# A change to a kernel

A Trainium2 kernel in raw Bass. Each change is traced through the code before it is run; then its result is given, and at the end why.

## The inputs

From the reference program:

~~~python
D_MODEL = 1024
BATCH = 1
SEQ = 512
DEPTH = 2
CHUNK = 64
N_META = 16
PAD_FRONT = 128 - N_META
Q_BLOCK = 128
NORM_EPS = 1e-6
NEG_INF = -1e30
A_HEADS = 8
A_DIM = 64
IDX_HEADS = 8
IDX_DIM = 64
IDX_SCALE = (IDX_DIM ** -0.5) * (IDX_HEADS ** -0.5)
TOPK_MAX = 256
B_HEADS = 4
B_DK = 64
B_DV = 128
GLA_GATE_RANK = 16
GLA_TAU = 16.0
C_HEADS = 4
C_DK = 64
C_DV = 128
ROPE_BASE = 10000.0
D_HEADS = 8
D_DIM = 64
REL_BUCKETS = 32
REL_MAX_DIST = 128
SPLIT_AB = (A_HEADS * A_DIM, A_HEADS * A_DIM, A_HEADS * A_DIM, A_HEADS * A_DIM,
            IDX_HEADS * IDX_DIM, IDX_DIM, IDX_HEADS,
            B_HEADS * B_DK, B_HEADS * B_DK, B_HEADS * B_DV, B_HEADS * B_DV, GLA_GATE_RANK)
SPLIT_CD = (C_HEADS * C_DK, C_HEADS * C_DK, C_HEADS * C_DV, C_HEADS * C_DV,
            D_HEADS * D_DIM, D_HEADS * D_DIM, D_HEADS * D_DIM, D_HEADS * D_DIM)
W_AB = sum(SPLIT_AB)
W_CD = sum(SPLIT_CD)
MIX_AB = A_HEADS * A_DIM + B_HEADS * B_DV
N_EVEN = (DEPTH + 1) // 2
def setup_inputs(seed=0):
    out = dict(first_inputs(seed))
    for name, value in second_inputs(seed + 1).items():
        if name != "x":
            out[name + "_2"] = value
    return out
def setup_inputs(seed=0):
    import zlib
    import numpy as np
    out = dict(_drawn_inputs(seed))
    spreads = {}
    factors = {'rel_bias': 6.849,
     'a_q_a_norm_2': 8.0,
     'a_kv_a_norm_2': 6.006,
     'a_q_head_norm_2': 8.0,
     'a_k_head_norm_2': 8.0,
     'ffn2_norm_2': 8.0,
     'a_pool_scale_2': 7.666}
    for name, (base, spread) in spreads.items():
        noise = np.random.default_rng([zlib.crc32(name.encode()), seed]).standard_normal(out[name].shape)
        drawn = base * np.exp(spread * noise) if base else spread * noise
        out[name] = __import__('jax').numpy.asarray(drawn.astype(out[name].dtype))
    for name, factor in factors.items():
        out[name] = (out[name] * factor).astype(out[name].dtype)
    return out
~~~

## The kernel

This version passes the check below. Parts that the changes do not touch are left out, as marked.

~~~python
import numpy as np
import concourse.bass as bass
from concourse import mybir
from contextlib import ExitStack
F32 = mybir.dt.float32
F32R = mybir.dt.float32r
BF16 = mybir.dt.bfloat16
ALU = mybir.AluOpType
ACT = mybir.ActivationFunctionType
AX = mybir.AxisListType
P = 128
D = 1024
KT = D // P
SEQ = 512
META = 16
# ... lines 16 to 30 left out
LH = 4
# ... lines 32 to 45 left out
def shape_constants():
    out = {}
    p = np.arange(P)
    out["ident"] = np.eye(P)
# ... lines 50 to 63 left out
    lg = np.log(1.0 - 2.0 ** (-5.0 - np.arange(LH)))
    out["decay"] = np.concatenate([np.where(same, np.exp(lg[h] * np.maximum(c - s, 0)), 0.0) for h in range(LH)], 1)
    out["chunk_tri"] = np.concatenate([same * 1.0] * 2, 1)
    i = np.arange(CH)
    out["xi"] = np.concatenate([np.exp(lg[2 * q + p // HD][:, None] * (i + 1)[None, :]) for q in range(2)], 1)
    out["zeta"] = np.stack([np.exp(lg[h] * (CH - 1 - p % CH)) for h in range(LH)], 1)
    out["zeta_meta"] = np.stack([np.exp(lg[h] * (META - 1 - np.minimum(p, META - 1))) for h in range(LH)], 1)
    out["chunk_decay"] = np.stack([np.exp(lg[2 * q + p // HD] * CH) for q in range(2)], 1)
# ... lines 72 to 114 left out
        self.weight, self.rows, self.cols, self.evac, self.form, self.bank = weight, rows, cols, evac, form, bank
# ... lines 116 to 213 left out
def program(nc, inp, const_in, buckets_in, out, bias_line):
    ctx = ExitStack()
    sems = {}
    def S(name):
        if name not in sems:
            sems[name] = ctx.enter_context(nc.semaphore(name))
        return sems[name]
    ps = ctx.enter_context(nc.psum_tensor("ps", [P, 8, 512], F32))
# ... lines 222 to 228 left out
    XA, XB = 16512, 20736
# ... lines 230 to 238 left out
    ident = const("ident")
# ... lines 240 to 248 left out
    agT = at("agT", 34096, [P, 4, T])
# ... lines 250 to 279 left out
    weighed = at("weighed", XA, [P, 512])
    factors = at("factors", XA + 512, [P, 512])
    bm = at("bm", 17536, [P, 2, T])
    mx = at("mx", 37552, [P, 2 + 2 * HEADS, 1])
    lg = at("lg", 41840, [P, 2, T])
    pt_first = at("pt_first", 42896, [P, 2, 5 * P])
    pt = at("pt", XB, [P, 4, 5 * P])
# ... lines 287 to 327 left out
    both = at("both", 29744, [P, SEQ])
# ... lines 329 to 477 left out
        for x, bank in enumerate((0, 1, 0)):
# ... lines 479 to 564 left out
        bank = bank_of(blk.unit0 + i)
# ... lines 566 to 737 left out
        if m >= 2:
            act.wait_ge(S("square_added"), n - 1)
        nc.scalar.activation(tmp[:, m % 2, 0:SEQ], lat_src(m), ACT.Square).then_inc(S("square"), 1)
    def lat_dve(dve, m):
        n = tiles_before["qlat"][1] + m
        dve.wait_ge(S("norm_high"), n + 1)
        nc.vector.scalar_tensor_tensor(out=latl[:, m, :], in0=lat_src(m), scalar=lat_gain(m), in1=lath[:, m, :].bitcast(F32), op0=ALU.mult,
                                       op1=ALU.subtract).then_inc(S("norm_low"), 1)
        dve.wait_ge(S("square"), n + 1)
        acc = lat_squares[:, m // 3, :]
        if m in (0, 3):
            nc.vector.tensor_copy(acc, tmp[:, m % 2, 0:SEQ]).then_inc(S("square_added"), 1)
        else:
            dve.wait_ge(S("square_added"), n)
            nc.vector.tensor_tensor(acc, acc, tmp[:, m % 2, 0:SEQ], ALU.add).then_inc(S("square_added"), 1)
    def lat_sum_pe(pe):
        pe.wait_ge(S("square_added"), tiles_before["kvlat"][1] + 2)
        for which in range(2):
            for t in range(NT):
                last = nc.tensor.matmul(ps[:, 4, which * NT + t:which * NT + t + 1], lat_squares[:, which, t * P:(t + 1) * P], const("minus_one", 0, 1),
                                        start=True, stop=True)
            last.then_inc(S("norm_summed"), 1)
    def lat_root_act(act):
        act.wait_ge(S("norm_summed"), tiles_before["kvlat"][0] + 1)
        for which, n in ((0, 3 * P), (1, 2 * P)):
            nc.scalar.activation(rl[:, which * NT:(which + 1) * NT], ps[:, 4, which * NT:(which + 1) * NT], ACT.Sqrt, scale=-1.0 / n,
                                 bias=EPS).then_inc(S("norm_root"), 1)
    def lat_scale_dve(dve):
        dve.wait_ge(S("norm_root"), roots_before["kvlat"] + 1)
        nc.vector.reciprocal(rl[:, :], rl[:, :]).then_inc(S("parts_ready"), 1)
    def lat_ready(pe, m0):
        n = tiles_before["qlat"][1] + m0
        return lambda k: pe.wait_ge(S("norm_low"), n + k + 1)
    def chain_of(*gens):
        for g in gens:
            yield from g
    chain = {}
    def step(eng, ins):
        key = "dve_step" if eng is dve_e[0] else "act_step" if eng is act_e[0] else "pool_step"
        chain[key] = chain.get(key, 0) + 1
        ins.then_inc(S(key), 1)
        eng.wait_ge(S(key), chain[key])
    dve_e, act_e, pe_e = [None], [None], [None]
    def tri_const(kind):
        return (lambda p_: const("chunk_tri")) if kind == "gla" else (lambda p_: const("decay", 256 * p_, 256))
    def gate_dve(dve, tag, i, src, gate, tile0, tile, off=0):
        gate_mul(dve, tag, i, src, gate, tile, off)
        gate_low(dve, tag, i, tile0, tile, off)
    def gate_mul(dve, tag, i, src, gate, tile, off=0):
        c0, n = token_tile(tile)
        c0 -= off
        dve.wait_ge(S(tag + "_turned"), i + 1)
        if i >= 2:
            dve.wait_ge(S(tag + "_mix_low"), i - 1)
        t4 = tmp[:, i % 2, 0:4 * n].rearrange("p (q c) -> p q c", q=4)
        s4 = src.rearrange("p (q c) -> p q c", q=4)[:, :, 0:n]
        if gate is None:
            ins = nc.vector.tensor_copy(t4, s4)
        else:
            ins = nc.vector.tensor_tensor(t4, s4, gate[:, :, c0:c0 + n], ALU.mult)
        ins.then_inc(S(tag + "_gated"), 1)
    def gate_low(dve, tag, i, tile0, tile, off=0):
        c0, n = token_tile(tile)
        c0 -= off
        t4 = tmp[:, i % 2, 0:4 * n].rearrange("p (q c) -> p q c", q=4)
        hi, lo = mixparts[tag](tile0)
        dve.wait_ge(S(tag + "_mix_high"), i + 1)
        nc.vector.tensor_tensor(lo[:, :, c0:c0 + n], t4, hi[:, :, c0:c0 + n].bitcast(F32), ALU.subtract).then_inc(S(tag + "_mix_low"), 1)
    def gate_act(act, tag, i, tile0, tile, off=0):
        c0, n = token_tile(tile)
        c0 -= off
        act.wait_ge(S(tag + "_gated"), i + 1)
        t4 = tmp[:, i % 2, 0:4 * n].rearrange("p (q c) -> p q c", q=4)
        nc.scalar.activation(mixparts[tag](tile0)[0][:, :, c0:c0 + n], t4, ACT.Copy).then_inc(S(tag + "_mix_high"), 1)
    class Soft:
        def __init__(self, tag, tiles, q, k, v, width, scale, bias, off, lg, pt, weighed, factors, mx, gate, tile0, meta, banks, fill=None, between=None,
                     gate_ready=None, spare=None, one_bank=False, negated=False, pairs=False):
            self.tag, self.tiles, self.q, self.k, self.v = tag, tiles, q, k, v
            self.width, self.scale, self.bias, self.off, self.lg, self.pt = width, scale, bias, off, lg, pt
            self.weighed, self.factors, self.mx, self.gate, self.tile0, self.meta = weighed, factors, mx, gate, tile0, meta
# ... lines 818 to 823 stand in the diff
        def probs(self, i):
            return pt_first[:, i % 2, :] if i < self.skip else self.pt[:, i % 4, :]
        def probs_free(self, i):
            return i - 1 if i < self.skip else i - 3
        def sums(self, ti):
            return 2 + HEADS * (ti % 2)
        def tail_slots(self, ti):
            c0, n = token_tile(self.tiles[ti])
            return c0 - self.off, n
        def parts(self, i):
            return 1 if self.one_bank or self.width(self.steps[i][0]) <= 512 else 2
        def score_bank(self, i):
            if self.one_bank:
                return self.score_at[i % len(self.score_at)]
            if self.parts(i) == 1:
                return self.score_at[0] + i % 2
            return self.score_at[i % 2]
        def flat(self, i):
            s0 = self.score_bank(i)
            return ps[:, s0:s0 + self.parts(i), :].rearrange("p b c -> p (b c)")
        def scores_free(self, i):
            if self.one_bank:
                return i + 1 - len(self.score_at)
            return i - i % 2
    def soft_pe(pe, A, ready):
        tg = A.tag
        ready(pe)
        N = len(A.steps)
        def scores(i):
            t, h = A.steps[i]
            c0, n = token_tile(t)
            c0 -= A.off
            parts = A.parts(i)
            w = A.width(t)
            if A.scores_free(i) > 0:
                pe.wait_ge(S(tg + "_logits"), A.scores_free(i))
            if A.spare:
                A.spare(i)
            for x in range(parts):
                for y in range(2 if A.pairs else 1):
                    last = nc.tensor.matmul(ps[0:n, A.score_bank(i + y) + x, 0:min(w - 512 * x, 512)], A.q(h + y, c0, n), A.k(h + y, 512 * x, min(w - 512 * x, 512)),
                                            start=True, stop=True)
                    if x == parts - 1:
                        last.then_inc(S(tg + "_scores"), 1)
        def turn(i):
            t, h = A.steps[i]
            c0, n = token_tile(t)
            pe.wait_ge(S(tg + "_exp"), i + 1)
            if i >= len(A.turn_at) + A.skip:
# ... lines 873 to 882 stand in the diff
            last.then_inc(S(tg + "_probs_turned"), 1)
        def values(i):
            t, h = A.steps[i]
            c0, n = token_tile(t)
            ti, p_ = i // HEADS, h // 2
            if i + 1 >= A.skip:
# ... lines 889 to 896 stand in the diff
                for y in range(2):
                    last = nc.tensor.matmul(ps[y * HD:(y + 1) * HD, A.out_at[ti % 2], p_ * P:p_ * P + n], A.v(kt, h + y), A.probs(i + y)[:, a0:a0 + n],
                                            start=(x == 0), stop=(x == len(kts) - 1))
                    if x == len(kts) - 1:
                        last.then_inc(S(tg + "_values"), 1)
        def spread(ti):
            c0, n = A.tail_slots(ti)
            last_step = min(HEADS * ti + 9, N - 1)
            pe.wait_ge(S(tg + "_recip"), ti + 1)
            if A.meta:
                pe.wait_ge(S(tg + "_meta_out"), last_step + 1)
            else:
                pe.wait_ge(S(tg + "_turned_out"), N if ti == len(A.tiles) - 1 else last_step)
            for p_ in range(4):
                last = nc.tensor.transpose(ps[:, A.spread_at, p_ * P:p_ * P + n], A.factors[0:n, p_ * P:(p_ + 1) * P], ident[0:n, 0:n])
            last.then_inc(S(tg + "_spread"), 1)
        scores(0)
        if not A.pairs:
            scores(1)
        A.fill(0)
        for i in range(N):
            turn(i)
            if i + 2 < N and not (A.pairs and i % 2):
                scores(i + 2)
            if i % 2 == 0 and i:
                values(i - 2)
            if i % HEADS == 1 and i > HEADS:
                spread(i // HEADS - 1)
            if i:
                A.fill(i)
        spread(len(A.tiles) - 1)
        values(N - 2)
    def soft_dve(dve, A, ready):
        tg = A.tag
        ready(dve)
        N = len(A.steps)
        def logits(i):
            t, h = A.steps[i]
            c0, n = token_tile(t)
            w = A.width(t)
            dve.wait_ge(S(tg + "_scores"), i + 1)
            if i >= 2:
                dve.wait_ge(S(tg + "_probs_turned"), i - 1)
            b = A.bias(dve, i, t, h, n, w)
            s0 = A.score_bank(i)
            if A.negated:
                nc.vector.tensor_tensor_reduce(out=A.lg[0:n, i % 2, 0:w], in0=A.flat(i)[0:n, 0:w], in1=b, scale=A.scale(t, n, h), scalar=BIG,
                                               op0=ALU.add, op1=ALU.min, accum_out=A.mx[0:n, i % 2, :]).then_inc(S(tg + "_logits"), 1)
                return
            if A.parts(i) == 1:
                o, z = A.lg[0:n, i % 2, 0:w], ps[0:n, s0, 0:w]
            else:
                o, z, b = halves(A.lg[0:n, i % 2, 0:w], w), ps[0:n, s0:s0 + 2, 0:w // 2], halves(b, w)
            nc.vector.scalar_tensor_tensor(out=o, in0=z, scalar=A.scale(t, n, h), in1=b, op0=ALU.mult, op1=ALU.add).then_inc(S(tg + "_logits"), 1)
            dve.wait_ge(S(tg + "_logits"), i + 1)
            nc.vector.tensor_reduce(A.mx[0:n, i % 2, :], A.lg[0:n, i % 2, 0:w], AX.X, ALU.max, negate=True).then_inc(S(tg + "_max"), 1)
        def meta_out(i):
            t, h = A.steps[i]
            c0, n = token_tile(t)
# ... lines 956 to 962 stand in the diff
            r = A.mx[0:n, A.sums(ti):A.sums(ti) + HEADS, :]
            step(dve, nc.vector.reciprocal(r, r))
            nc.vector.tensor_copy(A.factors[0:n, :].rearrange("p (h e) -> p h e", h=HEADS), r.broadcast_to([n, HEADS, HD])).then_inc(S(tg + "_recip"), 1)
        def weigh(ti):
            c0, n = A.tail_slots(ti)
            dve.wait_ge(S(tg + "_spread"), ti + 1)
            w4 = A.weighed[:, 0:4 * n].rearrange("p (q c) -> p q c", q=4)
            s4 = ps[:, A.spread_at, :].rearrange("p (q c) -> p q c", q=4)[:, :, 0:n]
            if A.gate is None:
                ins = nc.vector.tensor_copy(w4, s4)
            else:
                A.gate_ready(dve)
                ins = nc.vector.tensor_tensor(w4, s4, A.gate[:, :, c0:c0 + n], ALU.mult)
            ins.then_inc(S(tg + "_weighed"), 1)
        def gated(ti):
            c0, n = A.tail_slots(ti)
            dve.wait_ge(S(tg + "_weighed"), ti + 1)
            dve.wait_ge(S(tg + "_values"), HEADS * ti + HEADS)
            if ti >= 2:
                dve.wait_ge(S(tg + "_mix_low"), ti - 1)
            w4 = A.weighed[:, 0:4 * n].rearrange("p (q c) -> p q c", q=4)
            s4 = ps[:, A.out_at[ti % 2], :].rearrange("p (q c) -> p q c", q=4)[:, :, 0:n]
            t4 = tmp[:, ti % 2, 0:4 * n].rearrange("p (q c) -> p q c", q=4)
            nc.vector.tensor_tensor(t4, s4, w4, ALU.mult).then_inc(S(tg + "_gated"), 1)
        logits(0)
        logits(1)
        for i in range(N):
            ti = i // HEADS - 1
            if ti >= 0 and i % HEADS == 0:
                invert(ti)
            if A.between:
                A.between(dve, i)
            if A.meta:
                meta_out(i)
            if i + 2 < N:
                logits(i + 2)
            if ti >= 0 and i % HEADS == 1:
                weigh(ti)
                gated(ti)
            if ti >= 0 and i % HEADS == 3:
                gate_low(dve, tg, ti, A.tile0, A.tiles[ti], A.off)
        ti = len(A.tiles) - 1
        invert(ti)
        weigh(ti)
        gated(ti)
        gate_low(dve, tg, ti, A.tile0, A.tiles[ti], A.off)
    def soft_act(act, A, ready):
        tg = A.tag
        ready(act)
        N = len(A.steps)
        def exps(i):
            t, h = A.steps[i]
            c0, n = token_tile(t)
            ti = i // HEADS
            act.wait_ge(S(tg + ("_logits" if A.negated else "_max")), i + 1)
            if ti >= 2 and h == 0:
                act.wait_ge(S(tg + "_recip"), ti - 1)
            w = A.width(t)
            x = A.sums(ti) + h
            nc.scalar.activation(A.lg[0:n, i % 2, 0:w], A.lg[0:n, i % 2, 0:w], ACT.Exp, bias=A.mx[0:n, i % 2, :], scale=-1.0 if A.negated else 1.0,
                                 accum_out=A.mx[0:n, x, :]).then_inc(S(tg + "_exp"), 1)
        def turned(i):
            t, h = A.steps[i]
            c0, n = token_tile(t)
            act.wait_ge(S(tg + "_probs_turned"), i + 1)
            if A.probs_free(i) > 0:
                act.wait_ge(S(tg + "_values"), A.probs_free(i))
            nc.scalar.activation(A.probs(i)[:, 0:t * P], ps[:, A.turn_at[i % len(A.turn_at)], 0:t * P], ACT.Copy).then_inc(S(tg + "_turned_out"), 1)
        for i in range(N):
            exps(i)
            if i >= 1 + A.skip:
                turned(i - 1)
            if A.between:
                A.between(act, i)
            if i % HEADS == 2 and i > 2:
                gate_act(act, tg, i // HEADS - 1, A.tile0, A.tiles[i // HEADS - 1], A.off)
        turned(N - 1)
        gate_act(act, tg, len(A.tiles) - 1, A.tile0, A.tiles[-1], A.off)
    AFTER = ("mla", "ffn2", "conv", None)
    def ffn_blocks(f):
# ... lines 1043 to 1420 left out
    def second_pe(pe):
# ... lines 1422 to 1427 left out
        for t in range(NT):
            last = nc.tensor.transpose(ps[:, 5, t * ROPE:(t + 1) * ROPE], kr[:, t * P:(t + 1) * P], ident[0:ROPE, 0:ROPE])
# ... lines 1430 to 1444 left out
        def heads_pe(n):
# ... lines 1446 to 1451 left out
            for g in range(2):
                for h in range(4):
                    last = nc.tensor.transpose(ps[0:MQK, 4 + 2 * (n % 2) + g, h * P:(h + 1) * P], x[:, 4 * g + h, :], ident)
# ... lines 1455 to 1470 left out
        pool_unit()
        heads_pe(7)
        pool_unit()
        def mla_fill(i):
            for _ in range(MLA_KSTEPS[i]):
                next(pool_steps)
        mla.fill = mla_fill
        soft_pe(pe, mla, lambda e: e.wait_ge(S("head_out"), 4 * NT))
        pe.wait_ge(S("evac_dve"), evacs_before(M_OUT, "D"))
        gemm_halves(pe, M_OUT, lambda m: GH[:, 4 + m, :], lambda m: GL[:, 4 + m, :], lambda e, h: e.wait_ge(S("mla_mix_low"), NT if h else 2))
        for b in range(M_OUT + 1, F1):
            gemm(pe, b, lambda m: GH[:, 4 + m, :], lambda m: GL[:, 4 + m, :])
        ffn_pe(pe, 1)
        ffn_pe(pe, 2)
        for b in range(C_IN, CV_OUT):
            gemm(pe, b, n2, l2, late_ready(pe, "conv") if b == C_IN else None, "conv" if b == C_IN else None)
        for b in range(CV_OUT, CV_OUT + 4):
            gemm(pe, b, g2, gl2, (lambda k: pe.wait_ge(S("conv_low"), k + 1)) if b == CV_OUT else None)
        ffn_pe(pe, 3)
        for g in range(2 * NT):
            t, k0 = g // 2, 4 * (g % 2)
            if g >= 4:
                pe.wait_ge(S("out_copied"), g - 3)
            for k in range(4):
                if g < 2:
                    pe.wait_ge(S("evac_dve"), UNITS[len(UNITS) - KT + k0 + k][1])
                last = nc.tensor.transpose(ps[:, 4 + g % 4, k * P:(k + 1) * P], H[:, k0 + k, META + t * P:META + (t + 1) * P], ident)
            last.then_inc(S("out_turned"), 1)
    OG = FIRST["out_gla"]
    og = [(OG + q, i) for q in range(4) for i in range(2)]
    def steps_in(units):
        return sum(BLOCKS[b].kts for b, i in units)
    AV, AG = FIRST["av"], FIRST["ag"]
    av_units = [(AV + q, i) for q in range(2) for i in range(NT + 1)]
    ag = [(AG + q, i) for q in range(2) for i in range(2)]
    DSA_KSTEPS = [8, 8, 4, 4, 4, 4, 2, 2] + [2] * 7 + [1] * 14 + [0] * 11
    dsa_units = ag + og
    def dsa_unit_ends():
        ends, done, x = [], 0, 0
        for i, n in enumerate(DSA_KSTEPS):
            done += n
            while x < len(dsa_units) and done >= steps_in(dsa_units[:x + 1]):
                ends.append(i)
                x += 1
        return ends
    DSA_ENDS = dsa_unit_ends()
    def dsa_evict_dve(dve, n):
        b, x = dsa_units[n]
        u = BLOCKS[b].unit0 + x
        if b < OG:
            ab_dve(dve, b, x)
        else:
            j = 2 * (b - OG) + x
            dve.wait_ge(S("unit_done"), u + 1)
            nc.vector.tensor_tensor(halves(H[:, j, :], T), banks(bank_of(u), T), halves(H[:, j, :], T), ALU.add).then_inc(S("evac_dve"), 1)
    def dsa_evict_act(act, n):
        b, x = dsa_units[n]
        if x == 1 and b < OG:
            ab_act(act, b, 0)
            ab_act(act, b, 1)
            if b == OG - 1:
                nc.scalar.preload_act_table_set("natural_log_exp_and_others")
        elif x == 1:
            split_high(act, b + 2)
    LATE_ROUNDS = 6
    def dsa_between(eng, i):
        if eng is dve_e[0] and i <= LATE_ROUNDS:
            next(dsa.rounds, None)
        for n, end in enumerate(DSA_ENDS):
            if eng is act_e[0]:
                if end == i - 1:
                    dsa_evict_act(eng, n)
                if end == i - 2 and dsa_units[n] == (OG - 1, 1):
                    split_high(eng, OG + 1)
            elif end == i - 1:
                dsa_evict_dve(eng, n)
        if eng is dve_e[0] and i == 7:
            eng.wait_ge(S("unit_done"), BLOCKS[ag[-1][0]].unit0 + ag[-1][1] + 1)
            step(eng, nc.vector.memset(pt[:, :, 4 * P:5 * P], 0.0))
    dsa = Soft("dsa", [0, 1, 2, 3, 4],
# ... lines 1551 to 1557 stand in the diff
            pe_e[0].wait_ge(S("evac_dve"), evacs_before(FIRST["out_dsa"], "D"))
    def units_of(name):
        b = FIRST[name]
        n = {"aq": 2, "ak": 2, "av": 2, "ag": 2, "bv": 2, "bg": 2, "iq": 2}.get(name, 1)
        return [(b + q, i) for q in range(n) for i in range(len(BLOCKS[b].evac))]
    PAIRS = HEADS // 2
    def strip_of(h, at_, n, w):
        a = strip[0:n, h, T - 1 - at_:T - at_]
        return bass.AP(a.tensor, a.offset, [list(a.ap[0]), [-1, w]])
    def strip_at(t):
        return T - P if t == 0 else SEQ - P * t
    def bm_of(i):
        return (bm_first if i < 3 * HEADS else bm)[:, i % 2, :]
    def dsa_bias(dve, i, t, h, n, w):
        if t == 0:
            return strip_of(h, 400, n, w)
        dve.wait_ge(S("bias_masked"), i - HEADS + 1)
        return bm_of(i)[0:n, 0:w]
    dsa.bias = dsa_bias
    halfT = T // 2
    bq, bk, aq, ak = (units_of(n) for n in ("bq", "bk", "aq", "ak"))
    GLA_KSTEPS = [14, 14, 14, 14, 12, 12, 12, 12, 12, 12]
    GLA_FILL = [[x for n, x in enumerate(aq + ak) if sum(GLA_KSTEPS[:i]) < 8 * (n + 1) <= sum(GLA_KSTEPS[:i + 1])] for i in range(len(GLA_KSTEPS))]
    def index_pe(pe, steps):
        pe.wait_ge(S("evac_act"), evacs_before(FIRST["bv"], "A"))
        pe.wait_ge(S("evac_dve"), 1)
        for n in range(NT * PAIRS):
            j, p_ = n // PAIRS, n % PAIRS
            if n:
                pe.wait_ge(S("index_relu"), 2 * n)
            w = SCW[j] // 2
            for x in range(2):
                for h in range(2):
                    r = slice(h * HD, h * HD + HD)
                    last = nc.tensor.matmul(ps[:, 4 + 2 * h + x, 0:w], iqT[r, p_, j * P:(j + 1) * P], ikT[r, x * w:(x + 1) * w], start=True, stop=True)
                    if x == 1:
                        last.then_inc(S("index_scores"), 1)
            next(steps)
            next(steps)
            if n == 0:
                pe.wait_ge(S("evac_dve"), 2)
                for j in range(NT):
                    last = nc.tensor.matmul(ps[:, 2, j * 8:(j + 1) * 8], baw[32:40, META + j * P:META + (j + 1) * P], ident[32:40, 32:40],
                                            start=True, stop=True)
                last.then_inc(S("head_weights"), 1)
                pe.wait_ge(S("head_weights_out"), 1)
        pe.wait_ge(S("index_relu"), NT * HEADS)
        pe.wait_ge(S("side_in"), 16)
        for p_ in range(2):
            for x in range(2):
                last = nc.tensor.matmul(ps[:, 4 + 2 * p_ + x, 0:halfT], gate_w2[:, p_ * P:(p_ + 1) * P],
                                        baw[0:16, x * halfT:(x + 1) * halfT], start=True, stop=True)
        last.then_inc(S("gate_logits"), 1)
    def index_act(act):
        act.wait_ge(S("bias_stored"), 16)
        for i in range(NT * HEADS):
            act.wait_ge(S("index_scores"), i + 1)
            if i >= 4:
                act.wait_ge(S("index_added"), i - 3)
            w = SCW[i // HEADS]
            nc.scalar.activation(halves(relu[:, i % 4, 0:w], w), ps[:, 4 + 2 * (i % 2):6 + 2 * (i % 2), 0:w // 2], ACT.Relu).then_inc(S("index_relu"), 1)
            if i == 18:
                split_high(act, FIRST["bq"] + 2)
        split_high(act, FIRST["bk"] + 2)
        act.wait_ge(S("gate_logits"), 1)
        act.wait_ge(S("index_added"), NT * HEADS)
        for p_ in range(2):
            g = gain[:, ROW_AT["gla_gate_b"] + p_:ROW_AT["gla_gate_b"] + p_ + 1]
            ins = nc.scalar.activation(halves(e1[:, p_, :], T), banks(4 + 2 * p_, T), ACT.Abs, bias=g)
        ins.then_inc(S("gate_abs"), 1)
        nc.scalar.preload_act_table_set("natural_log_exp_and_others")
        act.wait_ge(S("gate_abs"), 1)
        step(act, nc.scalar.activation(e1[:, :, :], e1[:, :, :], ACT.Exp, scale=-1.0))
        nc.scalar.activation(e1[:, :, :], e1[:, :, :], ACT.Ln, bias=1.0).then_inc(S("gate_ln"), 1)
        for i in range(3):
            ab_act(act, FIRST["bv"], i)
        act.wait_ge(S("decay_summed"), 1)
        nc.scalar.activation(e1[:, :, :], bc[:, :, :], ACT.Exp, scale=1.0 / 16).then_inc(S("decays"), 1)
        nc.scalar.activation(e2[:, :, :], bc[:, :, :], ACT.Exp, scale=-1.0 / 16).then_inc(S("decays"), 1)
        act.wait_ge(S("decay_left"), 1)
# ... lines 1638 to 1700 left out
    def ab_act(act, b, i):
# ... lines 1702 to 1715 left out
        elif name in ("ag", "bg"):
            g = {"ag": agT, "bg": bgT}[name][:, m, :]
# ... lines 1718 to 1721 left out
    def ab_dve(dve, b, i):
# ... lines 1723 to 1738 left out
        dst = (baw[:, :] if i else ikT[:, :]) if name == "narrow" else {"bq": bqT, "bk": bkT, "bg": bgT, "ag": agT}[name][:, m, :]
# ... lines 1740 to 1838 left out
    def keys_pe(pe, L, steps, fill):
        for t in range(NT + 1):
# ... lines 1841 to 1845 left out
            for p_ in range(2):
                last = nc.tensor.transpose(ps[0:n, 4 + t % 4, p_ * P:(p_ + 1) * P], L.kf[:, p_, c0:c0 + n], ident)
# ... lines 1848 to 1859 left out
    def lin_turn(pe, L, t):
# ... lines 1861 to 1863 left out
        if k:
            pe.wait_ge(S(L.tag + "_gated"), k)
        for q in range(4):
            last = nc.tensor.transpose(ps[:, 5, q * P:q * P + n], L.ob[0:n, t % 2, q * P:(q + 1) * P], ident[0:n, 0:n])
        last.then_inc(S(L.tag + "_turned"), 1)
    def lin_pe(pe, L, steps):
        tg = L.tag
        pe.wait_ge(S(tg + "_keys_out"), NT + 1)
        def begin(i):
# ... lines 1873 to 1884 left out
            if p_ and t - L.tiles_off >= 2:
                pe.wait_ge(S(tg + "_gated"), t - L.tiles_off - 1)
# ... lines 1887 to 1936 left out
        tg = L.tag
# ... lines 1938 to 1978 left out
        tg = L.tag
# ... lines 1980 to 2369 left out
    def _(dve):
# ... lines 2371 to 2419 left out
        nc.vector.tensor_copy(ident16[:, :], ident)
# ... lines 2421 to 2433 left out
    def _(pe):
# ... lines 2435 to 2438 left out
        for k in range(KT):
            last = nc.tensor.transpose(ps[:, 4, k * META:(k + 1) * META], xm[:, k * P:(k + 1) * P], ident[0:META, 0:META])
        last.then_inc(S("turned_in"), 1)
        for g in range(2 * NT):
# ... lines 2443 to 2450 left out
            for k in range(4):
                last = nc.tensor.transpose(ps[:, 4 + (g + 1) % 4, k * P:(k + 1) * P], xt[:, t, (k0 + k) * P:(k0 + k + 1) * P], ident)
            last.then_inc(S("turned_in"), 1)
        pe.wait_ge(S("rows_in"), 16 * len(ROWS))
        nc.tensor.transpose(ps[:, 0, 0:NROWS], rows[:, :], ident[0:NROWS, 0:NROWS]).then_inc(S("gain_turned"), 1)
# ... lines 2456 to 2556 left out
~~~

## The check

Each version is built for the chip and then run in the instruction-level simulator with its race detector on. The run must end, and the outputs must be finite and agree with the reference within bounds. A version can fail by a data race, a semaphore race, a deadlock, NaN or inf, wrong values, a read of memory that it has not written, or a refusal by the build. The simulator fills memory that was never written with NaN and refuses most reads of bytes that still belong to an earlier tile. The race detector takes semaphore waits and drains, with what follows from them, as order. Queue order serves between TensorE's matmuls and transposes, except in the row-tile case below; on another engine it does not order a compute instruction's write after an earlier compute instruction's read, whatever the distance. It also counts as data races, when nothing orders them, two engines on one PSUM bank and 32-partition quadrant, reads included; two matmuls from different row tiles of one tiling mode into one bank and quadrant; and two Pool instructions in which different Q7 cores both read or both write the same 16 partitions, the cores being counted from each operand's start partition. A wait on an engine's compute instruction covers its earlier compute instructions. Most reads of SBUF or PSUM bytes last written under another tensor's name are refused, padding included.

## Change 1, to the kernel above

~~~diff
--- before.py
+++ after.py
@@ -818,6 +818,7 @@
             self.score_at, self.turn_at, self.meta_at, self.out_at = banks
             self.fill, self.between, self.gate_ready, self.spare = fill, between, gate_ready, spare
             self.one_bank, self.negated, self.pairs = one_bank, negated, pairs
+            self.out_deep = len(set(self.out_at))
             self.skip = HEADS * meta
             self.steps = [(t, h) for t in tiles for h in range(HEADS)]
             self.spread_at = self.meta_at if meta else self.turn_at[0]
@@ -873,10 +874,10 @@
                 pe.wait_ge(S(tg + "_turned_out"), i + 1 - len(A.turn_at) - A.skip)
             if i % HEADS == 2 and i > HEADS:
                 pe.wait_ge(S(tg + "_weighed"), i // HEADS)
-            if A.meta and i >= 1:
-                pe.wait_ge(S(tg + "_meta_out"), i)
+            if A.meta and i >= 2:
+                pe.wait_ge(S(tg + "_meta_out"), i - 1)
             if A.meta:
-                last = nc.tensor.transpose(ps[0:META, A.meta_at, 0:n], A.lg[0:n, i % 2, 0:META], ident[0:n, 0:n])
+                last = nc.tensor.transpose(ps[0:META, A.meta_at, i % 2 * P:i % 2 * P + n], A.lg[0:n, i % 2, 0:META], ident[0:n, 0:n])
             k0 = META if A.meta else 0
             for j in range(t):
                 last = nc.tensor.transpose(ps[:, A.turn_at[i % len(A.turn_at)], j * P:j * P + n], A.lg[0:n, i % 2, k0 + j * P:k0 + (j + 1) * P], ident[0:n, 0:n])
@@ -889,8 +890,8 @@
                 pe.wait_ge(S(tg + "_turned_out"), i + 2 - A.skip)
             if A.meta:
                 pe.wait_ge(S(tg + "_meta_out"), i + 2)
-            if h == 0 and ti >= 2:
-                pe.wait_ge(S(tg + "_gated"), ti - 1)
+            if h == 0 and ti >= A.out_deep:
+                pe.wait_ge(S(tg + "_gated"), ti + 1 - A.out_deep)
             kts = ([0] if A.meta else []) + list(range(1, t + 1))
             for x, kt in enumerate(kts):
                 a0 = 4 * P if kt == 0 else (kt - 1) * P
@@ -956,7 +957,7 @@
             dve.wait_ge(S(tg + "_probs_turned"), i + 1)
             if A.probs_free(i) > 0:
                 dve.wait_ge(S(tg + "_values"), A.probs_free(i))
-            nc.vector.tensor_copy(A.probs(i)[0:META, 4 * P:4 * P + n], ps[0:META, A.meta_at, 0:n]).then_inc(S(tg + "_meta_out"), 1)
+            nc.vector.tensor_copy(A.probs(i)[0:META, 4 * P:4 * P + n], ps[0:META, A.meta_at, i % 2 * P:i % 2 * P + n]).then_inc(S(tg + "_meta_out"), 1)
         def invert(ti):
             c0, n = A.tail_slots(ti)
             dve.wait_ge(S(tg + "_exp"), HEADS * ti + HEADS)
@@ -1551,7 +1552,7 @@
                lambda h, c0, n: aqT[(h % 2) * HD:(h % 2) * HD + HD, h // 2, c0:c0 + n],
                lambda h, c0, n: akT[(h % 2) * HD:(h % 2) * HD + HD, h // 2, c0:c0 + n],
                lambda kt, h: av[:, kt, h * HD:(h + 1) * HD],
-               lambda t: META + P * t, lambda t, n, h: -1.0, None, 0, lg, pt, weighed, factors, mx, agT, 0, True, ((0, 5), (2,), 3, (4, 7)),
+               lambda t: META + P * t, lambda t, n, h: -1.0, None, 0, lg, pt, weighed, factors, mx, agT, 0, True, ((0, 5), (2, 7), 3, (4, 4)),
                None, dsa_between, lambda e: e.wait_ge(S("gate_silu"), 8), lambda i: dsa_spare(i), negated=True, pairs=True)
     def dsa_spare(i):
         if i == 4 * HEADS:
~~~

### Trace

1. The diff, hunk by hunk.
 - Hunk 1 adds `self.out_deep = len(set(self.out_at))`, a Python number: 1 for `(4, 4)`, 2 for two distinct banks.
 - Hunk 2, in `turn`, weakens the wait on `_meta_out` from `i` (for i >= 1) to `i - 1` (for i >= 2). It also moves the meta transpose in bank `meta_at` to columns `i % 2 * P`, so 0..127 or 128..255.
 - Hunk 3, in `values`, makes the `_gated` wait depend on `out_deep`.
 - Hunk 4, in `meta_out`, reads the same alternating columns of bank `meta_at`.
 - Hunk 5 gives `dsa` the banks `((0, 5), (2, 7), 3, (4, 4))`: turn banks 2 and 7, output bank 4 only.

2. Who sets `out_deep`, and what of other users of `Soft`? It follows the assignment of `self.out_at`, so the name exists. With two distinct banks the wait is `ti >= 2` and `_gated >= ti - 1`, as before. The constructor of `mla` is left out, so its banks are unknown. If its `meta` is false, the meta hunks do not touch it.

3. Output bank 4 for every tile: can tile ti's values overwrite tile ti-1 before DVE reads it?
 - `values(8*ti)` runs in PE trip 8ti+2 and now waits `_gated >= ti`, which is met by `gated(ti-1)`, the last reader of bank 4.
 - At ti = 1, `values(8)` waits `_gated >= 1`. At ti = 4, `values(32)` waits `_gated >= 4`.
 - Bank 4 is never written and read at once on account of this hunk.

4. Does that wait deadlock? Take ti = 1.
 - `gated(0)` comes in DVE trip 9, after `meta_out(9)`, `logits(11)` and `weigh(0)`. It needs `_values >= 8`.
 - `values(6)` in PE trip 8 brings `_values` to 8.
 - `weigh(0)` needs `spread(0)`, which PE issues in trip 9. `logits(11)` needs `_scores >= 12`, issued as a pair by `scores(10)` in trip 8, and `_probs_turned >= 10`, from `turn(9)`.
 - All of these stand in front of `values(8)` on the PE queue. `scores(12)` in trip 10 waits `_logits >= 12`, met by `logits(11)`.
 - The last tile's `gated(4)` needs 40 values, given by `values(38)`. The waits can all be met.

5. Turn banks 2 and 7.
 - For i < 8, t = 0 and `range(t)` is empty, so neither bank is written. `turn(8)` writes bank 2 and `turn(9)` bank 7.
 - `turn(10)` waits `_turned_out >= 10 + 1 - 2 - 8 = 1`, the copy of step 8 out of bank 2. `turn(11)` waits 2, the copy of step 9 out of bank 7. `turn(39)` waits 30, whose last copy is step 37, also bank 7. The depth matches the number of banks.
 - `turned` reads `A.turn_at[i % len(A.turn_at)]`, the same index.

6. Is bank 7 free at `turn(9)`? Formerly dsa first wrote it in `values(8)`, one trip later. `turn(9)` waits `_exp >= 10`, and `exps(9)` waits `_logits >= 10`, so ACT and DVE work ahead of those is covered, including earlier phases and the `ag` evictions. The bank map of the fill units is left out. `spread_at` stays at bank 3 because `meta` is true.

7. The meta bank: are the two column halves enough to keep PE and DVE apart? The pair of lines is `ps[0:META, A.meta_at, i % 2 * P:...]`, written by PE in `turn(i)`, and the same slice read by DVE in `meta_out(i)`. The bytes of steps i and i-1 are disjoint. Both lie in bank 3, partitions 0..15, quadrant 0. The Trainium skill's PSUM page says that a different address in the same bank and quadrant still collides, and that any two engines there must be ordered. So `turn(i)` has to follow `meta_out(i-1)` even with other columns.

8. Does some other wait order `meta_out(i-1)` before `turn(i)`? First trips:
 - PE issues `turn(0)` and increments `_probs_turned` to 1, on which `meta_out(0)` starts reading bank 3.
 - PE then issues `scores(2)`, which waits `_logits >= 2`. That is `logits(1)`, issued by DVE before its loop and so before `meta_out(0)`.
 - `turn(1)` waits `_exp >= 2`; `exps(1)` waits `_logits >= 2`, the same early instruction. The old wait `_meta_out >= 1` is gone at i = 1.
 - The filler's inner waits between them are not all printed, so a trip without filler settles it better.

9. A late trip, 30 to 31, where `DSA_KSTEPS` is 0 (indices 29 to 39).
 - Trip 30: `turn(30)`, which increments `_probs_turned` to 31. Then `scores(32)` waits `_logits >= 32`, that is `logits(31)`, issued in DVE trip 29 after `meta_out(29)`. Then `values(28)` waits `_meta_out >= 30`, covering `meta_out(29)`, `_turned_out >= 22`, and no `_gated` since h = 4.
 - `dsa_spare(32)` waits on `evac_dve` for units before `out_dsa`, whose `og` units end by trip 28 and are evicted one trip later; that does not reach `meta_out(30)`.
 - Trip 31: `turn(31)` waits `_exp >= 32`, `_turned_out >= 22` and `_meta_out >= 30`. `exps(31)` hangs on `logits(31)`, again from DVE trip 29. Neither ACT nor DVE has to have passed `meta_out(30)`.
 - Thus PE's transpose of step 31 into bank 3, columns 128..255, and DVE's copy of step 30 out of bank 3, columns 0..127, are unordered. `meta_out(30)` becomes ready exactly when `turn(30)` ends.

10. A middle even trip, i = 12: `turn(12)` waits `_meta_out >= 11`, covering `meta_out(10)`. `exps(12)` follows `logits(12)`, in DVE trip 10. `meta_out(11)` comes in DVE trip 11 and is not covered either. Both parities are open.

11. Does `spread` into bank 3 suffer too? `spread(0)` in trip 9 waits `_meta_out >= last_step + 1 = 10`, so all meta reads up to step 9 are over. `turn(10)` waits `_weighed >= 1`, so the spread is read before bank 3 is rewritten. That closes.

12. Weighing. The transposes and copies keep legal operands, and by bytes no value is lost, so finite wrong values are not the first sign. The merged output bank and deeper turn banks are covered by their waits. The relaxed `_meta_out` wait leaves a TensorE write and a VectorE read on bank 3, quadrant 0 with nothing between them, from the first steps on; the race detector counts that as a conflict. The forecast is a data race.

Verdict before the run: it fails with a data race (chance of passing: 4 in 100).

### Result

The version failed with a data race.

~~~text
PsumBankConflict: PSUM bank conflict (core 0): DVE READ(ps) and the earlier PE WRITE(ps) both use PSUM bank 3, partitions 0-31, and nothing orders them: the earlier instruction is PE instruction #1734 and engine DVE is only synchronized with PE instructions through #1731.
Prior Instruction I-11724 :  PE Matmult wait:S[dsa_exp]>=2 out=[dt.float32@ps_set+1664:[[4096, 16], [1, 16]]] in=[dt.float32@K0_53_set:[[512, 16], [1, 16]], dt.float32@lg_100_set+528:[[1056, 16], [1, 16]]] start_tensor_calc=True stop_tensor_calc=True is_transpose=True tile_size=(32, 32) tile_position=(0, 0)  update:S[dsa_probs_turned]++1
Current Instruction I-5954 : DVE TensorCopy wait:S[dsa_probs_turned]>=1 out=[dt.float32@pt_first_101_set+512:[[1280, 16], [1, 16]]] in=[dt.float32@ps_set+1536:[[4096, 16], [1, 16]]]  update:S[dsa_meta_out]++1
~~~

## Trying a fix

Steps 7 to 9 found this fault. PE #1734, waiting `dsa_exp` >= 2, is `turn(1)` at 1664, bank 3 column 128; the DVE copy, waiting `dsa_probs_turned` >= 1, is `meta_out(0)` at 1536. `turn(i)` must wait `_meta_out` >= `i`; only that wait is at fault.

~~~diff
--- before.py
+++ after.py
@@ -875,6 +875,6 @@
             if i % HEADS == 2 and i > HEADS:
                 pe.wait_ge(S(tg + "_weighed"), i // HEADS)
-            if A.meta and i >= 2:
-                pe.wait_ge(S(tg + "_meta_out"), i - 1)
+            if A.meta and i >= 1:
+                pe.wait_ge(S(tg + "_meta_out"), i)
             if A.meta:
                 last = nc.tensor.transpose(ps[0:META, A.meta_at, i % 2 * P:i % 2 * P + n], A.lg[0:n, i % 2, 0:META], ident[0:n, 0:n])
~~~

With `_meta_out` >= `i`, every DVE read of bank 3 by step i-1 ends before `turn(i)` writes there, and `meta_out(i)` already waits for that write. `meta_out(i-1)` needs `turn(i-1)` and values issued earlier, so no cycle arises. The alternating columns, turn banks 2 and 7 and output bank 4 stay. The remaining risk is bank 7 at `turn(9)` against left-out users, but `_exp` >= 10 and the former use by `values(8)` make that small. Chance of passing: 90 in 100.

The patched version passed the check.

The run confirms that the restored wait removes the conflict; the patched version was not run on a chip. This cures the fault. It gives up the overlap of `turn(i)` with `meta_out(i-1)`, so the column halves no longer serve a purpose. The forecast's "every DVE read of bank 3" is too wide: `weigh` also reads it, and `_weighed` covers that read.

## Why change 1 failed

The deciding rule is the message's own, and the Trainium skill's PSUM page states it too: two engines on one bank and 32-partition quadrant collide, whatever the address. Before the change, the `_meta_out` wait at `i` ordered each meta transpose after the previous copy.

On a chip an overlap in time would raise `PSUM_COLLISION`, with wrong data for the colliding read. The missing order allows that overlap; whether it occurs in a given run is not shown.

The trace in hindsight. The forecast was right. Step 7 decided it by testing the bank and quadrant instead of the columns, and step 8 traced the very pair in the message. Steps 9 and 10 showed the same gap at later trips; no run shows those, since the check stopped at the first. One sentence of step 8 is false: no filler stands between `turn(0)` and `turn(1)` on the PE queue. `A.fill(0)` is called before the loop, so ahead of `turn(0)`, and inside the loop `if i:` skips the filler in trip 0.

So the waits that step 8 left open do not exist for that pair, and the printed lines alone settle it. Step 6 left the fill units' bank map open. The patched version keeps banks 2 and 7 as turn banks and bank 4 as the only output bank, and it passed, so the check found no fault in that use of the banks.

To carry over. When a change splits a PSUM bank into column halves and loosens the wait between the engine that writes and the one that reads, test the order per bank and 32-partition quadrant; disjoint columns do not replace the wait.
